# Chunk decay totals taken from the suffix-sum matmul, moved by DMA and transposed on the tensor engine

A Trainium2 kernel in raw Bass, reviewed for correctness before it was run.

## The reference

~~~python
import jax, jax.numpy as jnp
from jax import lax
import numpy as np
D_MODEL = 1024
BATCH = 1
SEQ = 2048
DEPTH = 1
CHUNK = 64
EPS = 1e-6
GLA_HEADS = 4
GLA_DK = D_MODEL // 2 // GLA_HEADS
GLA_DV = D_MODEL // GLA_HEADS
GLA_RANK = 16
GLA_TAU = 16.0
SWA_HD = 64
SWA_HEADS = D_MODEL // SWA_HD
SWA_KV_HEADS = max(SWA_HEADS // 8, 1)
WINDOW = 128
WINDOW_CHUNKS = max(WINDOW // CHUNK, 1)
ROPE_THETA = 10000.0
GLA_QK = GLA_HEADS * GLA_DK
GLA_V = GLA_HEADS * GLA_DV
SWA_Q = SWA_HEADS * SWA_HD
SWA_KV = SWA_KV_HEADS * SWA_HD
SPLITS = (GLA_QK, GLA_QK, GLA_V, GLA_RANK, GLA_V, SWA_Q, SWA_KV, SWA_KV, SWA_Q, D_MODEL, D_MODEL)
D_IN = GLA_QK + GLA_QK + GLA_V + GLA_RANK + GLA_V + SWA_Q + SWA_KV + SWA_KV + SWA_Q + D_MODEL + D_MODEL
kernel_name = "hybrid_gla_swa_sink_gated_merge"
def rmsnorm(x, g):
    xf = x.astype(jnp.float32)
    y = xf * lax.rsqrt(jnp.mean(xf * xf, axis=-1, keepdims=True) + EPS)
    return (y * g.astype(jnp.float32)).astype(x.dtype)
def split_cols(t):
    out = []
    start = 0
    for w in SPLITS:
        out.append(t[..., start:start + w])
        start += w
    return out
def rope(x, positions):
    dh = x.shape[-1]
    half = dh // 2
    inv_freq = ROPE_THETA ** (-jnp.arange(half, dtype=jnp.float32) / half)
    ang = positions.astype(jnp.float32)[..., None] * inv_freq
    cos = jnp.cos(ang)[:, :, None, :]
    sin = jnp.sin(ang)[:, :, None, :]
    xf = x.astype(jnp.float32)
    x1, x2 = xf[..., :half], xf[..., half:]
    return jnp.concatenate([x1 * cos - x2 * sin, x2 * cos + x1 * sin], axis=-1).astype(x.dtype)
def gla_mixer(q, k, v, log_a):
    B, T, H, DK = q.shape
    DV = v.shape[-1]
    n_chunks = T // CHUNK
    def to_chunks(t):
        return jnp.moveaxis(t.astype(jnp.float32).reshape(B, n_chunks, CHUNK, H, t.shape[-1]), 1, 0)
    qc = to_chunks(q) * (DK ** -0.5)
    kc, vc, gc = to_chunks(k), to_chunks(v), to_chunks(log_a)
    def step(S, inp):
        q_, k_, v_, g_ = inp
        b = jnp.cumsum(g_, axis=1)
        b_last = b[:, -1]
        k_dec = k_ * jnp.exp(b_last[:, None] - b)
        S = S * jnp.exp(b_last)[..., None] + jnp.einsum('bchk,bchv->bhkv', k_dec, v_)
        o = jnp.einsum('bchk,bhkv->bchv', q_, S)
        return S, o
    S0 = jnp.zeros((B, H, DK, DV), jnp.float32)
    _, o = lax.scan(step, S0, (qc, kc, vc, gc))
    return jnp.moveaxis(o, 0, 1).reshape(B, T, H, DV)
def swa_sink_mixer(q, k, v, sinks):
    B, T, H, Dh = q.shape
    KV = k.shape[2]
    G = H // KV
    n_chunks = T // CHUNK
    qc = q.astype(jnp.float32).reshape(B, n_chunks, CHUNK, KV, G, Dh)
    kc = k.astype(jnp.float32).reshape(B, n_chunks, CHUNK, KV, Dh)
    vc = v.astype(jnp.float32).reshape(B, n_chunks, CHUNK, KV, Dh)
    def band(t):
        shifted = [jnp.pad(t, ((0, 0), (j, 0), (0, 0), (0, 0), (0, 0)))[:, :n_chunks]
                   for j in range(WINDOW_CHUNKS - 1, -1, -1)]
        return jnp.concatenate(shifted, axis=2)
    kb, vb = band(kc), band(vc)
    key_chunk = jnp.arange(n_chunks)[:, None] - jnp.arange(WINDOW_CHUNKS - 1, -1, -1)[None, :]
    valid = jnp.repeat(key_chunk >= 0, CHUNK, axis=1)
    s = jnp.einsum('bnqkgd,bnskd->bnkgqs', qc, kb) * (Dh ** -0.5)
    s = jnp.where(valid[None, :, None, None, None, :], s, -jnp.inf)
    sink = jnp.broadcast_to(sinks.astype(jnp.float32).reshape(1, 1, KV, G, 1, 1), s.shape[:-1] + (1,))
    p = jax.nn.softmax(jnp.concatenate([s, sink], axis=-1), axis=-1)[..., :-1]
    o = jnp.einsum('bnkgqs,bnskd->bnqkgd', p, vb)
    return o.reshape(B, T, H, Dh)
def setup_inputs(seed: int = 0) -> dict:
    key = jax.random.key(seed)
    ks = jax.random.split(key, 16)
    f32 = jnp.float32
    x = jax.random.normal(ks[0], (BATCH, SEQ, D_MODEL), f32)
    offset = jax.random.randint(ks[1], (BATCH, 1), 0, 4096, dtype=jnp.int32)
    positions = (offset + jnp.arange(SEQ, dtype=jnp.int32)[None, :]).astype(jnp.int32)
    g_pre = 1.0 + 0.02 * jax.random.normal(ks[2], (DEPTH, D_MODEL), f32)
    w_in = jax.random.normal(ks[3], (DEPTH, D_MODEL, D_IN), f32) * D_MODEL ** -0.5
    w_decay_up = jax.random.normal(ks[4], (DEPTH, GLA_RANK, GLA_QK), f32) * GLA_RANK ** -0.5
    b_decay_up = 0.1 * jax.random.normal(ks[5], (DEPTH, GLA_QK), f32)
    g_gla = 1.0 + 0.02 * jax.random.normal(ks[6], (DEPTH, GLA_HEADS, GLA_DV), f32)
    attn_sinks = 0.5 * jax.random.normal(ks[7], (DEPTH, SWA_HEADS), f32)
    w_branch_gla = jax.random.normal(ks[8], (DEPTH, GLA_V, D_MODEL), f32) * GLA_V ** -0.5
    w_branch_swa = jax.random.normal(ks[9], (DEPTH, SWA_Q, D_MODEL), f32) * SWA_Q ** -0.5
    b_merge = 0.02 * jax.random.normal(ks[10], (DEPTH, 2 * D_MODEL), f32)
    w_out = jax.random.normal(ks[11], (DEPTH, D_MODEL, D_MODEL), f32) * D_MODEL ** -0.5
    g_post = 1.0 + 0.02 * jax.random.normal(ks[12], (DEPTH, D_MODEL), f32)
    return {"x": x, "positions": positions, "g_pre": g_pre, "w_in": w_in,
            "w_decay_up": w_decay_up, "b_decay_up": b_decay_up, "g_gla": g_gla,
            "attn_sinks": attn_sinks, "w_branch_gla": w_branch_gla, "w_branch_swa": w_branch_swa,
            "b_merge": b_merge, "w_out": w_out, "g_post": g_post}
def reference(x, positions, g_pre, w_in, w_decay_up, b_decay_up, g_gla, attn_sinks,
              w_branch_gla, w_branch_swa, b_merge, w_out, g_post):
    B, T, _ = x.shape
    for layer in range(DEPTH):
        h = rmsnorm(x, g_pre[layer])
        proj = jnp.einsum('btd,de->bte', h, w_in[layer])
        (q_a, k_a, v_a, lr_a, z_a, q_b, k_b, v_b, z_b, m_a, m_b) = split_cols(proj)
        decay_logit = jnp.einsum('btr,rk->btk', lr_a, w_decay_up[layer]) + b_decay_up[layer]
        log_a = jax.nn.log_sigmoid(decay_logit.astype(jnp.float32)) / GLA_TAU
        o_a = gla_mixer(q_a.reshape(B, T, GLA_HEADS, GLA_DK), k_a.reshape(B, T, GLA_HEADS, GLA_DK),
                        v_a.reshape(B, T, GLA_HEADS, GLA_DV), log_a.reshape(B, T, GLA_HEADS, GLA_DK))
        o_a = rmsnorm(o_a, g_gla[layer]).reshape(B, T, GLA_V).astype(x.dtype) * jax.nn.silu(z_a)
        y_a = jnp.einsum('bte,ed->btd', o_a, w_branch_gla[layer])
        qb = rope(q_b.reshape(B, T, SWA_HEADS, SWA_HD), positions)
        kb = rope(k_b.reshape(B, T, SWA_KV_HEADS, SWA_HD), positions)
        o_b = swa_sink_mixer(qb, kb, v_b.reshape(B, T, SWA_KV_HEADS, SWA_HD), attn_sinks[layer])
        o_b = o_b.reshape(B, T, SWA_Q).astype(x.dtype) * jax.nn.silu(z_b)
        y_b = jnp.einsum('bte,ed->btd', o_b, w_branch_swa[layer])
        gate_a = jax.nn.sigmoid(m_a + b_merge[layer, :D_MODEL])
        gate_b = jax.nn.sigmoid(m_b + b_merge[layer, D_MODEL:])
        y = gate_a * y_a + gate_b * y_b
        out = jnp.einsum('btd,de->bte', y, w_out[layer])
        x = x + rmsnorm(out, g_post[layer])
    return x
_drawn_inputs = setup_inputs
def setup_inputs(seed=0):
    import zlib
    import numpy as np
    out = dict(_drawn_inputs(seed))
    spreads = {}
    factors = {'g_gla': 3.944, 'attn_sinks': 8.0, 'b_merge': 8.0, 'g_post': 4.081}
    for name, (base, spread) in spreads.items():
        noise = np.random.default_rng([zlib.crc32(name.encode()), seed]).standard_normal(out[name].shape)
        drawn = base * np.exp(spread * noise) if base else spread * noise
        out[name] = __import__('jax').numpy.asarray(drawn.astype(out[name].dtype))
    for name, factor in factors.items():
        out[name] = (out[name] * factor).astype(out[name].dtype)
    return out
~~~

## The kernel before

This version passed the check below.

Parts that the change does not touch are left out, as marked.

~~~python
import numpy as np
import concourse.bass as bass
from concourse import mybir
from contextlib import ExitStack
P = 128
D = 1024
SEQ = 2048
TB = 512
NB = SEQ // TB
NT = TB // P
KD = D // P
CW = 256
HEADS_A, DK, DV = 4, 128, 256
CH = 64
HD = 64
GH = 8
RANK = 16
TAU = 16.0
EPS = 1e-6
NEG = -1e30
CHUNKS = ([("lr", 0), ("qA", 0), ("vA", 0), ("kA", 0), ("vA", 1), ("qA", 1), ("vA", 2), ("kA", 1),
           ("vA", 3), ("zA", 0), ("zA", 1), ("zA", 2), ("kvB", 0), ("qB", 0), ("qB", 1), ("zA", 3),
# ... lines 23 to 27 left out
NC = len(CHUNKS)
TOKEN_MAJOR = ("kA", "vA", "kvB", "qB", "out")
UNITS = [(2 * c + j, kind, idx, j) for c, (kind, idx) in enumerate(CHUNKS) for j in range(2)
         if not (kind == "lr" and j)]
NU = len(UNITS)
SLOTS = 2 * NC
UNIT_AT = {u: (kind, idx, j) for u, kind, idx, j in UNITS}
FREED_BY_ACT = [u for u, kind, _, _ in UNITS if kind in ("lr", "qA", "mA", "mB", "out")]
FREED_BY_DVE = [u for u, kind, _, _ in UNITS if kind not in ("lr", "qA", "mA", "mB", "out")]
SCRATCH_USERS = [u for u, kind, _, _ in UNITS if kind in ("kA", "zA", "zB", "kvB", "qB")]
NEWTON = 3
NPB = 3
DVE_HALVES = [(2, 0), (2, 1), (13, 1), (NC + 1, 1)]
POOL_HALVES = [(c, half) for c in range(2, NC + 2) for half in range(2) if (c, half) not in DVE_HALVES]
UNIT_LIST = [u for u, _, _, _ in UNITS]
# ... lines 43 to 52 left out
Z_UNITS = of_kind("zA", "zB")
V_UNITS, Q_UNITS, K_UNITS = of_kind("vA"), of_kind("qA"), of_kind("kA")
M_UNITS, YB_UNITS = of_kind("mA", "mB"), of_kind("yB")
ROPE_UNITS = of_kind("kvB", "qB")
OUT_UNITS = of_kind("out")
LOGITS = {3: (0, 1), 5: (2, 3)}
LOGIT_BANK = [0, 3, 4, 0]
SUFFIX = {5: (0, 1), 7: (2, 3)}
SUFFIX_BANK = [1, 3, 1, 3]
UPD = {8 + n: n for n in range(16)}
READ = {9 + n: n for n in range(16)}
OTR = {u: e for e, u in enumerate(of_kind("zA"))}
OTR_BANK = [3, 4, 3, 4, 3, 4, 2, 3]
KTR = 28
QTR = {32 + 3 * s: s for s in range(8)}
SCORE = {33 + 3 * s: s for s in range(8)}
PTR = {35 + 3 * s: s for s in range(8)}
PV = {36 + 3 * s: s for s in range(8)}
Y_SPLIT = {u + 1: (e,) for e, u in enumerate(YB_UNITS[:-1])}
Y_SPLIT[YB_UNITS[-1]] = (KD - 2, KD - 1)
XSTAT = {66 + t: t for t in range(NT)}
XRSTD = 70
XNORM = {71 + t: t for t in range(NT)}
XTR = {76 + g: (2 * g, 2 * g + 1) for g in range(4)}
def two_pi_parts(n):
    rest, parts = 2 * np.pi, []
    for _ in range(n - 1):
        unit = 2.0 ** (np.floor(np.log2(abs(rest))) - 6)
        part = float(np.round(rest / unit) * unit)
        parts.append(part)
        rest -= part
    return parts + [float(np.float32(rest))]
CONST_COLS = dict(ident=128, later=128, chunk_of=2, bias_row=1, one=1,
                  half_pi=1, inv_freq=32)
def const_array():
    c = {k: np.zeros((P, n), np.float32) for k, n in CONST_COLS.items()}
    r = np.arange(P)
    c["ident"][r, r] = 1
    c["later"][:] = (r[:, None] > r[None, :]) & (r[:, None] // CH == r[None, :] // CH)
    c["chunk_of"][r, r // CH] = 1
    c["bias_row"][2 * RANK] = 1
    c["one"][:] = 1
    c["half_pi"][:] = np.pi / 2
    c["inv_freq"][:] = (10000.0 ** (-np.arange(HD // 2) / (HD // 2))).astype(np.float32)
    return np.concatenate(list(c.values()), axis=1)
class Count:
    def __init__(self, sem, per_block, unit=1, done_before=0):
        self.sem, self.per, self.unit, self.done_before = sem, per_block, unit, done_before
    def credit(self, eng):
# ... lines 102 to 105 left out
def build(nc, x, w, w_decay, pos, cols, sinks, gpost, consts, out):
    f32, f32r, i32 = mybir.dt.float32, mybir.dt.float32r, mybir.dt.int32
    ALU, ACT, AX = mybir.AluOpType, mybir.ActivationFunctionType, mybir.AxisListType
    ds = bass.ds
    with ExitStack() as ctx:
        place = {"at": (nc.sbuf_base + 31) // 32 * 32}
        def region(nbytes):
            at = place["at"]
            place["at"] = at + nbytes
            return at
        def tile(name, shape, dt=f32, at=None):
            nbytes = 4 * int(np.prod(shape[1:]))
            return nc.alloc_sbuf_tensor_at(name, list(shape), dt,
# ... lines 119 to 139 left out
        y_hi = tile("y_hi", [P, KD, TB], f32r, at)
        y_lo = tile("y_lo", [P, KD, TB], f32r, at + 16 * K1)
        at = region(KD * TB * 4)
        oa = tile("oa", [P, NT, D], f32, at)
        y_sum = tile("y_sum", [P, KD, TB], f32, at)
        rows = tile("rows", [P, NT, D], f32, at)
        at = region(16 * K1)
        decay_w = tile("decay_w", [P, NT, HEADS_A * DK], f32, at)
        s_mid = tile("s_mid", [P, DV], f32, at + 12 * K1)
        soft1 = tile("soft1", [P, TB], f32, at + 14 * K1)
        k_rope = tile("k_rope", [P, NT, 2, 2, HD], f32, at)
        prob = [tile(f"prob{s}", [P, GH, P], f32, at + 4 * K1 * s) for s in range(2)]
        prob_t = tile("prob_t", [P, GH, P], f32, at + 8 * K1)
        q_t = [tile(f"q_t{s}", [P, NT, P], f32, at + (12 + 2 * s) * K1) for s in range(2)]
        x_in = tile("x_in", [P, NT, D], f32, at)
        at = region(8 * K1)
        gate = [tile(f"gate{s}", [P, TB], f32, at + 2 * K1 * s) for s in range(4)]
        soft = [tile("soft0", [P, TB], f32, at), soft1]
        log_a = [tile(f"log_a{s}", [P, TB], f32, at + (2 + 2 * s) * K1) for s in range(2)]
        lr_t = tile("lr_t", [P, TB], f32, at + 6 * K1)
        at = region(8 * K1)
        scratch = [[tile(f"scratch{s}{j}", [P, TB], f32, at + (4 * s + 2 * j) * K1) for j in range(2)]
                   for s in range(2)]
        pos_i = tile("pos_i", [P, NB * NT], i32, at + 6 * K1)
        pos_f = tile("pos_f", [P, NB * NT], f32, at + 7 * K1)
        state = tile("state", [P, HEADS_A, DV])
        k_odd = tile("k_odd", [P, 2, NT, P])
        k_even = tile("k_even", [P, 2, NT, P])
        v_odd = tile("v_odd", [P, NT, P])
        v_even = tile("v_even", [P, NT, P])
        cos = tile("cos", [P, NB * NT, HD // 2])
        sin = tile("sin", [P, NB * NT, HD // 2])
        gpost_sb = tile("gpost_sb", [P, D])
        wdecay_sb = tile("wdecay_sb", [64, HEADS_A * DK])
        const_sb = tile("const_sb", [P, sum(CONST_COLS.values())])
        cols_sb = tile("cols_sb", [P, 32])
        later_r = tile("later_r", [P, P], f32r)
        half_bm = tile("half_bm", [P, 16])
        quarter_g = tile("quarter_g", [P, 8])
        sink_sb = tile("sink_sb", [P, 16])
        no_chunk = tile("no_chunk", [P, 4, CH])
        decay_s = tile("decay_s", [P, NT, HEADS_A, 2])
        top = [tile(f"top{s}", [P, GH]) for s in range(2)]
        sink_e = [tile(f"sink_e{s}", [P, GH]) for s in range(2)]
        den = [tile(f"den{s}", [P, GH]) for s in range(2)]
        x_stat = tile("row_stat", [P, NT, 2, 6])
        x_sm = tile("row_terms", [P, 10, NT])
        o_stat = [tile(f"out_stat{j}", [P, 2, 2, 6]) for j in range(2)]
        o_sm = [tile(f"out_terms{j}", [P, 10, 2]) for j in range(2)]
        a_stat = tile("head_stat", [P, NT, 1, 6])
        a_sm = tile("head_terms", [P, 10, NT])
# ... lines 191 to 196 left out
        pu = [ctx.enter_context(nc.psum_tensor(f"pu{b}", [P, TB], f32)) for b in range(NPB)]
        pm = [ctx.enter_context(nc.psum_tensor(f"pm{b}", [P, TB], f32)) for b in range(5)]
        def count(name, per, unit=1, done_before=0):
            return Count(ctx.enter_context(nc.semaphore(name)), per, unit, done_before)
        def plain(name):
            return ctx.enter_context(nc.semaphore(name))
        const_in = plain("const_in")
        raw_in = [count(f"raw_in{h}", NC, 16, 2) for h in range(2)]
        x_in_ok = count("x_in_ok", NT, 16)
        x_res_ok = count("x_res_ok", NT, 16)
        stored = count("stored", NT, 16, NT)
        unit_done = count("unit_done", NU)
        logits_ok = count("logits_ok", NT)
        suffix_ok = count("suffix_ok", NT)
        upd_ok = count("upd_ok", 16)
        read_ok = count("read_ok", 16)
        otr_ok = count("otr_ok", KD)
        ktr_ok = count("ktr_ok", 2)
        qtr_ok = count("qtr_ok", 8)
        score_ok = count("score_ok", 8)
        ptr_ok = count("ptr_ok", 8)
        pv_ok = count("pv_ok", 8)
        xtr_ok = count("xtr_ok", KD, done_before=KD)
        w_hi_ok = count("w_hi_ok", 2 * NC, done_before=4)
        freed_act = count("freed_act", len(FREED_BY_ACT))
        act_seq = count("act_seq", NT)
        la_hi_ok = count("la_hi_ok", NT)
        softplus_ok = count("softplus_ok", NT)
        decay_ok = count("decay_ok", NT + 1)
        v_hi_ok = count("v_hi_ok", len(V_UNITS))
        kd_hi_ok = count("kd_hi_ok", len(K_UNITS))
        oa_ok = count("oa_ok", 16)
        z_tanh_ok = count("z_tanh_ok", len(Z_UNITS))
        g_hi_ok = count("g_hi_ok", len(Z_UNITS))
        k_odd_ok = count("k_odd_ok", 2)
        q_t_ok = count("q_t_ok", 8)
        p_exp_ok = count("p_exp_ok", 16)
# ... lines 234 to 244 left out
        RSTD_LINKS = 4 + 2 + 3 * NEWTON
        ROW_LINKS = 1 + RSTD_LINKS
# ... lines 247 to 263 left out
        o_dve_ok = count("o_dve_ok", 2)
        h_lo_ok = count("h_lo_ok", KD, done_before=KD)
        prep_ok = plain("prep_ok")
        x_rstd_ok = plain("x_rstd_ok")
        w_lo_ok = count("w_lo_ok", len(POOL_HALVES), done_before=3)
        scratch_free = count("scratch_free", len(SCRATCH_USERS))
        y_lo_ok = count("y_lo_ok", KD)
        o_pool_ok = count("o_pool_ok", 2)
        zeroed = plain("zeroed")
        ACT_COUNTS = [la_hi_ok, w_hi_ok, freed_act, act_seq, softplus_ok, decay_ok, v_hi_ok, kd_hi_ok,
                      oa_ok, z_tanh_ok, g_hi_ok, k_odd_ok, q_t_ok, p_exp_ok,
                      pt_even_ok, ob_ok, y_hi_ok, h_hi_ok]
        DVE_COUNTS = [la_lo_ok, w_lo_dve_ok, freed_dve, dve_seq, abs_ok, log_a_ok, state_ok, oa_norm_ok, gated_ok,
                      k_even_ok, v_even_ok, shift_ok, sink_d_ok, p_norm_ok, pt_odd_ok,
                      x_norm_ok, y_sum_ok, o_scaled_ok, o_dve_ok, h_lo_ok]
        PE_COUNTS = [unit_done, logits_ok, suffix_ok, upd_ok, read_ok, otr_ok, ktr_ok, qtr_ok,
                     score_ok, ptr_ok, pv_ok, xtr_ok]
        POOL_COUNTS = [w_lo_ok, scratch_free, y_lo_ok, o_pool_ok, stored]
        SP_COUNTS = raw_in + [x_in_ok, x_res_ok]
        def w_half_no(c, half):
            return 2 * c + half - 3
        def lo_part(c, half):
            made = (c + NC if c < 2 else c, half)
            halves, owner = (DVE_HALVES, w_lo_dve_ok) if made in DVE_HALVES else (POOL_HALVES, w_lo_ok)
            return owner, halves.index(made) + 1 - (len(halves) if c < 2 else 0)
# ... lines 289 to 292 left out
        def _(sp):
# ... lines 294 to 311 left out
            with sp.Fori(0, NB) as i:
                for c in range(2, NC + 2):
# ... lines 314 to 320 left out
                    if c == 39:
                        sp.wait_ge(unit_done.sem, unit_done.at(i, unit_no(75)))
                        load_x(x_res, i * TB, x_res_ok)
            for c in raw_in + [x_in_ok, x_res_ok, stored]:
                sp.wait_ge(c.sem, c.at(NB - 1, c.per))
        @block.tensor
        def _(pe):
# ... lines 328 to 332 left out
            def x_transpose(i, k):
                if k >= 4:
                    pe.wait_ge(h_lo_ok.sem, h_lo_ok.at(i, k - 3))
                for t in range(NT):
                    last = tr(pm[k % 4][:, t * P:(t + 1) * P], x_in[:, t, k * P:(k + 1) * P], cs["ident"])
                last.then_inc(xtr_ok.sem, 1)
            def unit(i, u):
                kind, idx, j = UNIT_AT[u]
# ... lines 341 to 378 left out
                else:
                    for k in range(KD):
                        for n, (b, a) in enumerate(passes(wh, wl, a_hi, a_lo)):
                            last = mm(bank[:, :], b[:, k, j * P:(j + 1) * P], a[:, k, :],
                                      start=(k == 0 and n == 0), stop=(k == KD - 1 and n == 2))
                last.then_inc(unit_done.sem, 1)
            def logits(i, t):
                pe.wait_ge(freed_act.sem, freed_act.at(i, 1))
                if t == 3:
                    pe.wait_ge(log_a_ok.sem, log_a_ok.at(i, 1))
                mm(pm[LOGIT_BANK[t]][:, :], lr_t[0:64, t * P:(t + 1) * P], wdecay_sb[:, :],
                   start=True, stop=True).then_inc(logits_ok.sem, 1)
            def suffix(i, t):
                pe.wait_ge(la_lo_ok.sem, la_lo_ok.at(i, t + 1))
                if t >= 2:
                    pe.wait_ge(decay_ok.sem, decay_ok.at(i, t - 1))
                g = log_a[t % 2]
                for m, a in enumerate((la_hi, la_lo)):
                    mm(pm[SUFFIX_BANK[t]][:, :], later_r[:, :], a[t % 2][:, :], start=(m == 0), stop=(m == 1))
                for h in range(HEADS_A):
                    o = (t * HEADS_A + h) * 2
                    last = mm(pm[2][:, o:o + 2], g[:, h * DK:(h + 1) * DK], cs["chunk_of"],
                              start=True, stop=True)
                last.then_inc(suffix_ok.sem, 1)
            def update(i, n):
                h, t = divmod(n, NT)
                if t % 2 == 0:
                    pe.wait_ge(freed_dve.sem, freed_dve.at(i, dve_no(V_UNITS[2 * h + t // 2])))
                    pe.wait_ge(scratch_free.sem, scratch_free.at(i, scratch_no(K_UNITS[2 * (h // 2) + t // 2])))
                if n == 0:
                    pe.wait_ge(decay_ok.sem, decay_ok.at(i, NT + 1))
                else:
                    pe.wait_ge(state_ok.sem, state_ok.at(i, 2 * n))
                for m, (a, b) in enumerate(passes(kd_hi, kd_lo, v_hi[h % 2], v_lo[h % 2])):
                    for c in range(2):
                        r = slice(c * CH, (c + 1) * CH)
                        last = mm(pm[c][:, 0:DV], a[r, t, (h % 2) * DK:(h % 2 + 1) * DK], b[r, t, :],
                                  start=(m == 0), stop=(m == 2))
                last.then_inc(upd_ok.sem, 1)
            def read_state(i, n):
                h, t = divmod(n, NT)
                pe.wait_ge(state_ok.sem, state_ok.at(i, 2 * n + 2))
                if t == 0:
                    pe.wait_ge(freed_act.sem, freed_act.at(i, act_no(Q_UNITS[h])))
                if n:
                    pe.wait_ge(oa_ok.sem, oa_ok.at(i, n))
                for c, s in enumerate((s_mid[:, :], state[:, h, :])):
                    tok = slice(t * P + c * CH, t * P + (c + 1) * CH)
                    last = mm(pm[2][c * CH:(c + 1) * CH, 0:DV], q_a[h // 2][:, h % 2, tok], s,
                              start=True, stop=True)
                last.then_inc(read_ok.sem, 1)
            def o_transpose(i, e):
                pe.wait_ge(oa_norm_ok.sem, oa_norm_ok.at(i, NT * (e // 2 + 1)))
# ... lines 432 to 435 left out
                for t in range(NT):
                    last = tr(pm[OTR_BANK[e]][:, t * P:(t + 1) * P], oa[:, t, e * P:(e + 1) * P],
                              cs["ident"])
                last.then_inc(otr_ok.sem, 1)
            def k_transpose(i):
                pe.wait_ge(scratch_free.sem, scratch_free.at(i, scratch_no(25)))
                pe.wait_ge(state_ok.sem, state_ok.at(i, 32))
                for g in range(2):
                    for t in range(NT):
                        last = tr(pm[g][:, t * P:(t + 1) * P],
                                  k_rope[:, t, g, :, :].rearrange("p a b -> p (a b)"), cs["ident"])
                    last.then_inc(ktr_ok.sem, 1)
            def q_transpose(i, s):
                g, t = divmod(s, NT)
# ... lines 450 to 455 left out
                for e in range(4):
                    last = tr(pm[4][:, e * P:(e + 1) * P],
                              q_rope[:, t, (4 * g + e) * P:(4 * g + e + 1) * P], cs["ident"])
                last.then_inc(qtr_ok.sem, 1)
            def scores_wait(i, s):
                pe.wait_ge(q_t_ok.sem, q_t_ok.at(i, s + 1))
                if s == 0:
                    pe.wait_ge(k_even_ok.sem, k_even_ok.at(i, 3))
                    pe.wait_ge(k_odd_ok.sem, k_odd_ok.at(i, 2))
                    pe.wait_ge(gated_ok.sem, gated_ok.at(i, 7))
                    mm(pm[1][:, 0:2], cs["ident"], cs["chunk_of"], start=True, stop=True)
                else:
                    pe.wait_ge(pt_even_ok.sem, pt_even_ok.at(i, s))
                    pe.wait_ge(pt_odd_ok.sem, pt_odd_ok.at(i, s))
            def scores(i, s):
                g, t = divmod(s, NT)
                q = q_t[s % 2]
                for e in range(4):
                    for par in range(2):
                        dims = slice(par * HD, (par + 1) * HD)
                        for c, keys in enumerate((k_even, k_odd)):
                            rows_ = slice(c * CH, (c + 1) * CH)
                            last = mm(pm[1 + par][rows_, e * P:(e + 1) * P],
                                      q[dims, e, rows_], keys[dims, g, t, :],
                                      start=True, stop=True)
                last.then_inc(score_ok.sem, 1)
            def p_transpose(i, s):
                pe.wait_ge(p_norm_ok.sem, p_norm_ok.at(i, s + 1))
                for hh in range(GH):
                    last = tr(pm[1 + hh // 4][:, (hh % 4) * P:(hh % 4 + 1) * P],
                              prob[s % 2][:, hh, :], cs["ident"])
                last.then_inc(ptr_ok.sem, 1)
            def p_times_v(i, s):
                g, t = divmod(s, NT)
# ... lines 490 to 496 left out
                for c, v in enumerate((v_even, v_odd)):
                    for par in range(2):
                        o = pm[3][par * HD:(par + 1) * HD, :].rearrange("p (e q) -> p e q", e=4)
                        last = mm(o[:, :, c * CH:(c + 1) * CH], v[:, t, g * HD:(g + 1) * HD],
                                  prob_t[:, par * 4:(par + 1) * 4, c * CH:(c + 1) * CH],
                                  start=True, stop=True)
                last.then_inc(pv_ok.sem, 1)
            pe.wait_ge(const_in, 48)
            pe.wait_ge(x_norm_ok.sem, x_norm_ok.at(-1, NT))
# ... lines 506 to 511 left out
            with pe.Fori(0, NB) as i:
                for u in range(SLOTS):
                    if u in LOGITS:
                        for t in LOGITS[u]:
                            logits(i, t)
                    if u in SUFFIX:
                        for t in SUFFIX[u]:
                            suffix(i, t)
                    if u in UPD:
                        update(i, UPD[u])
                    if u in READ:
                        read_state(i, READ[u])
                    if u in OTR:
                        o_transpose(i, OTR[u])
                    if u == KTR:
                        k_transpose(i)
                    if u in PTR:
                        p_transpose(i, PTR[u])
                    if u in QTR:
                        q_transpose(i, QTR[u])
# ... lines 532 to 546 left out
        def _(act):
            for c in ACT_COUNTS:
                c.credit(act)
            A = nc.scalar.activation
            seq = {"n": 0}
            def link(i, ins):
                seq["n"] += 1
                ins.then_inc(act_seq.sem, 1)
                act.wait_ge(act_seq.sem, act_seq.at(i, seq["n"]))
            def split_w(i, c, half):
                act.wait_ge(raw_in[half].sem, raw_in[half].at(i, c - 1))
                act.wait_ge(unit_done.sem, unit_done.at(i, unit_no(2 * c - 3) if c > 2 else c - 1))
                ks = slice(half * (KD // 2), (half + 1) * (KD // 2))
                A(w_hi[c % 2][:, ks, :], w_raw[half][:, :, :], ACT.Copy).then_inc(w_hi_ok.sem, 1)
            def x_split(i, k):
                act.wait_ge(xtr_ok.sem, xtr_ok.at(i, k + 1))
# ... lines 563 to 574 left out
            act.wait_ge(const_in, 48)
            A(later_r[:, :], cs["later"], ACT.Copy).then_inc(later_ok, 1)
            for k in range(KD):
                x_split(-1, k)
                if k % 4 == 3:
                    split_w(-1, NC + 1, k // 4)
            act.wait_ge(prep_ok, ROPE_PREP)
            A(sin[:, :, :].rearrange("p a b -> p (a b)"), ang[:, :], ACT.Sin).then_inc(trig_ok, 1)
            A(cos[:, :, :].rearrange("p a b -> p (a b)"), r_abs[:, :], ACT.Sin, scale=-1.0,
              bias=cs["half_pi"]).then_inc(trig_ok, 1)
            with act.Fori(0, NB) as i:
                seq["n"] = 0
                for u in range(SLOTS):
                    if u >= 2:
                        split_w(i, u // 2 + 1, u % 2)
                    if u in LOGITS:
                        for t in LOGITS[u]:
                            act.wait_ge(abs_ok.sem, abs_ok.at(i, t + 1))
                            link(i, A(soft[t % 2][:, :], soft[t % 2][:, :], ACT.Exp, scale=-1.0))
                        for t in LOGITS[u]:
                            A(soft[t % 2][:, :], soft[t % 2][:, :], ACT.Ln, bias=cs["one"]) \
                                .then_inc(softplus_ok.sem, 1)
                        for t in LOGITS[u]:
                            act.wait_ge(log_a_ok.sem, log_a_ok.at(i, t + 1))
                            if t >= 2:
                                act.wait_ge(suffix_ok.sem, suffix_ok.at(i, t - 1))
                            A(la_hi[t % 2][:, :], log_a[t % 2][:, :], ACT.Copy).then_inc(la_hi_ok.sem, 1)
                    if u in SUFFIX:
                        for t in SUFFIX[u]:
                            act.wait_ge(suffix_ok.sem, suffix_ok.at(i, t + 1))
                            A(decay_w[:, t, :], pm[SUFFIX_BANK[t]][:, :], ACT.Exp, scale=1.0 / TAU) \
                                .then_inc(decay_ok.sem, 1)
                            if t == NT - 1:
                                A(decay_s[:, :, :, :].rearrange("p a b c -> p (a b c)"),
                                  pm[2][:, 0:NT * HEADS_A * 2], ACT.Exp, scale=1.0 / TAU) \
                                    .then_inc(decay_ok.sem, 1)
                    if u in READ:
                        h, t = divmod(READ[u], NT)
                        act.wait_ge(read_ok.sem, read_ok.at(i, READ[u] + 1))
                        if READ[u] == 0:
                            act.wait_ge(stored.sem, stored.at(i, 0))
                        A(oa[:, t, h * DV:(h + 1) * DV], pm[2][:, 0:DV], ACT.Copy).then_inc(oa_ok.sem, 1)
                    if u == KTR:
                        for g in range(2):
                            act.wait_ge(ktr_ok.sem, ktr_ok.at(i, g + 1))
                            if g == 0:
                                act.wait_ge(k_even_ok.sem, k_even_ok.at(i, 1))
# ... lines 622 to 629 left out
                    if u in QTR:
                        s = QTR[u]
                        act.wait_ge(qtr_ok.sem, qtr_ok.at(i, s + 1))
                        if s >= 2:
                            act.wait_ge(score_ok.sem, score_ok.at(i, s - 1))
                        A(q_t[s % 2][:, :, :].rearrange("p a b -> p (a b)"), pm[4][:, :], ACT.Copy) \
                            .then_inc(q_t_ok.sem, 1)
                    if u in PV:
# ... lines 638 to 640 left out
                        A(ob[:, 4 * g:4 * g + 4, t * P:(t + 1) * P],
                          pm[3][:, :].rearrange("p (e q) -> p e q", e=4), ACT.Copy).then_inc(ob_ok.sem, 1)
                    if u in SCORE:
                        s = SCORE[u]
                        act.wait_ge(shift_ok.sem, shift_ok.at(i, s + 1))
                        A(prob[s % 2][:, :, :], prob[s % 2][:, :, :], ACT.Exp).then_inc(p_exp_ok.sem, 1)
                        act.wait_ge(sink_d_ok.sem, sink_d_ok.at(i, s + 1))
                        A(sink_e[s % 2][:, :], sink_e[s % 2][:, :], ACT.Exp).then_inc(p_exp_ok.sem, 1)
                    if u in XTR:
                        for k in XTR[u]:
                            x_split(i, k)
                    if u - 1 in Z_UNITS:
                        _, idx, j = UNIT_AT[u - 1]
                        act.wait_ge(gated_ok.sem, gated_ok.at(i, Z_UNITS.index(u - 1) + 1))
                        A(g_hi[:, 2 * idx + j, :], scratch[SCRATCH_USERS.index(u - 1) % 2][0][:, :],
                          ACT.Copy).then_inc(g_hi_ok.sem, 1)
                    if u == SLOTS - 1:
                        for half in range(2):
                            split_w(i, NC + 1, half)
                    for e in Y_SPLIT.get(u, ()):
                        act.wait_ge(y_sum_ok.sem, y_sum_ok.at(i, e + 1))
                        A(y_hi[:, e, :], y_sum[:, e, :], ACT.Copy).then_inc(y_hi_ok.sem, 1)
                    if u not in UNIT_AT:
                        continue
# ... lines 665 to 668 left out
                    if kind != "kA" and kind not in ("yA", "yB", "kvB", "qB"):
                        act.wait_ge(unit_done.sem, unit_done.at(i, unit_no(u)))
                    if kind == "lr":
                        A(lr_t[0:64, :], bank[0:64, :], ACT.Identity, bias=cs["bias_row"][0:64, :]) \
                            .then_inc(freed_act.sem, 1)
                    elif kind == "vA":
                        A(v_hi[idx % 2][:, 2 * j:2 * j + 2, :].rearrange("p a b -> p (a b)"), bank[:, :],
                          ACT.Copy).then_inc(v_hi_ok.sem, 1)
                    elif kind == "qA":
                        A(q_a[idx][:, j, :], bank[:, :], ACT.Copy, scale=DK ** -0.5) \
                            .then_inc(freed_act.sem, 1)
                    elif kind == "kA":
                        act.wait_ge(freed_dve.sem, freed_dve.at(i, dve_no(u)))
                        if idx:
                            act.wait_ge(upd_ok.sem, upd_ok.at(i, 2 * (j + 1) + NT))
                        A(kd_hi[:, 2 * j:2 * j + 2, :].rearrange("p a b -> p (a b)"), pair[0][:, :],
                          ACT.Copy).then_inc(kd_hi_ok.sem, 1)
                    elif kind in ("zA", "zB"):
                        act.wait_ge(scratch_free.sem, scratch_free.at(i, scratch_no(u) - 2))
                        A(pair[0][:, :], bank[:, :], ACT.Tanh, scale=0.5).then_inc(z_tanh_ok.sem, 1)
                    elif kind in ("mA", "mB"):
                        m = M_UNITS.index(u)
# ... lines 691 to 694 left out
                        A(gate[m % 4][:, :], bank[:, :], ACT.Tanh, scale=0.5,
                          bias=half_bm[:, m:m + 1]).then_inc(freed_act.sem, 1)
                    elif kind == "out":
                        if u == OUT_UNITS[0]:
                            act.wait_ge(y_lo_ok.sem, y_lo_ok.at(i, KD))
                        A(rows[:, 2 * j:2 * j + 2, idx * CW:(idx + 1) * CW],
                          bank[:, :].rearrange("p (a b) -> p a b", a=2), ACT.Copy) \
                            .then_inc(freed_act.sem, 1)
            assert seq["n"] == act_seq.per, seq
        @block.vector
        def _(dve):
            for c in DVE_COUNTS:
                c.credit(dve)
            V = nc.vector
# ... lines 709 to 713 left out
            def split_w(i, c, half):
                if (c, half) not in DVE_HALVES:
                    return
                dve.wait_ge(w_hi_ok.sem, w_hi_ok.at(i, w_half_no(c, half)))
                ks = slice(half * (KD // 2), (half + 1) * (KD // 2))
                V.tensor_tensor(w_lo[c % 2][:, ks, :], w_raw[half][:, :, :], as_f32(w_hi[c % 2][:, ks, :]),
# ... lines 720 to 765 left out
            def step(ins):
                prep["n"] += 1
                ins.then_inc(prep_ok, 1)
                dve.wait_ge(prep_ok, prep["n"])
            def whole_turns(scale):
                step(V.tensor_scalar(turns[:, :], ang[:, :], float(1 / (2 * np.pi * scale)), magic,
                                     ALU.mult, ALU.add))
# ... lines 773 to 826 left out
            with dve.Fori(0, NB) as i:
                seq["n"] = 0
                for u in range(SLOTS):
# ... lines 830 to 834 left out
                    if u in LOGITS:
                        for t in LOGITS[u]:
                            logit = pm[LOGIT_BANK[t]]
                            dve.wait_ge(logits_ok.sem, logits_ok.at(i, t + 1))
                            if t >= 2:
                                dve.wait_ge(log_a_ok.sem, log_a_ok.at(i, t - 1))
# ... lines 841 to 843 left out
                        for t in LOGITS[u]:
                            dve.wait_ge(softplus_ok.sem, softplus_ok.at(i, t + 1))
                            if t >= 2:
                                dve.wait_ge(suffix_ok.sem, suffix_ok.at(i, t - 1))
                            V.scalar_tensor_tensor(log_a[t % 2][:, :], pm[LOGIT_BANK[t]][:, :], 0.0,
                                                   soft[t % 2][:, :], ALU.min, ALU.subtract) \
                                .then_inc(log_a_ok.sem, 1)
                        for t in LOGITS[u]:
                            dve.wait_ge(la_hi_ok.sem, la_hi_ok.at(i, t + 1))
                            V.tensor_tensor(la_lo[t % 2][:, :], log_a[t % 2][:, :],
                                            as_f32(la_hi[t % 2][:, :]), ALU.subtract) \
                                .then_inc(la_lo_ok.sem, 1)
                    if u in UPD:
                        n = UPD[u]
                        h, t = divmod(n, NT)
                        dve.wait_ge(upd_ok.sem, upd_ok.at(i, n + 1))
                        if n == 0:
                            dve.wait_ge(decay_ok.sem, decay_ok.at(i, NT + 1))
                        dve.wait_ge(read_ok.sem, read_ok.at(i, n))
                        V.scalar_tensor_tensor(s_mid[:, :], state[:, h, :], decay_s[:, t, h, 0:1],
                                               pm[0][:, 0:DV], ALU.mult, ALU.add).then_inc(state_ok.sem, 1)
                        dve.wait_ge(state_ok.sem, state_ok.at(i, 2 * n + 1))
                        V.scalar_tensor_tensor(state[:, h, :], s_mid[:, :], decay_s[:, t, h, 1:2],
                                               pm[1][:, 0:DV], ALU.mult, ALU.add).then_inc(state_ok.sem, 1)
                    if u - 1 in READ:
                        h, t = divmod(READ[u - 1], NT)
                        dve.wait_ge(oa_ok.sem, oa_ok.at(i, READ[u - 1] + 1))
                        ins = V.bn_stats(a_stat[:, t, 0, :], oa[:, t, h * DV:(h + 1) * DV])
                        if t == NT - 1:
                            link(i, ins)
                            row_mean(i, a_stat, a_sm, DV)
                            row_rstd(i, a_sm)
# ... lines 876 to 879 left out
                    if u == KTR:
                        V.tensor_copy(k_even[:, :, 0, CH:P], k_odd[:, :, NT - 1, CH:P]) \
                            .then_inc(k_even_ok.sem, 1)
                        dve.wait_ge(k_odd_ok.sem, k_odd_ok.at(i, 2))
                        V.tensor_copy(k_even[:, :, :, 0:CH], k_odd[:, :, :, 0:CH]).then_inc(k_even_ok.sem, 1)
                        V.tensor_copy(k_even[:, :, 1:NT, CH:P], k_odd[:, :, 0:NT - 1, CH:P]) \
                            .then_inc(k_even_ok.sem, 1)
# ... lines 887 to 944 left out
                    if u - 1 in Z_UNITS:
# ... lines 946 to 949 left out
                        if kind == "zA":
                            dve.wait_ge(otr_ok.sem, otr_ok.at(i, e + 1))
                            V.scalar_tensor_tensor(pair[0][:, :], pm[OTR_BANK[e]][:, :], quarter_g[:, e:e + 1],
                                                   pair[0][:, :], ALU.mult, ALU.mult) \
# ... lines 954 to 965 left out
                    if kind == "vA":
                        dve.wait_ge(v_hi_ok.sem, v_hi_ok.at(i, V_UNITS.index(u) + 1))
                        hi = v_hi[idx % 2][:, 2 * j:2 * j + 2, :].rearrange("p a b -> p (a b)")
                        V.tensor_tensor(v_lo[idx % 2][:, 2 * j:2 * j + 2, :].rearrange("p a b -> p (a b)"),
                                        bank[:, :], as_f32(hi), ALU.subtract).then_inc(free, 1)
                    elif kind == "kA":
                        dve.wait_ge(unit_done.sem, unit_done.at(i, unit_no(u)))
                        dve.wait_ge(decay_ok.sem, decay_ok.at(i, 2 * j + 2))
                        dve.wait_ge(scratch_free.sem, scratch_free.at(i, scratch_no(u) - 2))
                        V.tensor_tensor(pair[0][:, :].rearrange("p (a b) -> p a b", a=2),
# ... lines 976 to 982 left out
                    elif kind == "yA":
                        e = 2 * idx + j
                        dve.wait_ge(freed_act.sem, freed_act.at(i, act_no(u - 2)))
                        dve.wait_ge(unit_done.sem, unit_done.at(i, unit_no(u)))
                        V.scalar_tensor_tensor(y_sum[:, e, :], gate[e % 4][:, :], 1.0, bank[:, :],
# ... lines 988 to 1031 left out
        def _(pool):
            for c in POOL_COUNTS:
                c.credit(pool)
            G = nc.gpsimd
            TT = G.tensor_tensor
# ... lines 1037 to 1122 left out
ROPE_PREP = 2 + 2 * (2 + 6) + 2
INS = ["x", "w", "w_decay", "pos", "cols", "sinks", "gpost", "consts"]
def kernel(x, positions, g_pre, w_in, w_decay_up, b_decay_up, g_gla, attn_sinks,
# ... lines 1126 to 1140 left out
    w_decay[:2 * RANK] = np.tile(np.asarray(w_decay_up)[0], (2, 1))
# ... lines 1142 to 1152 left out
    args = [nc.dram_tensor(f"in_{n}", arrays[n].shape, mybir.dt.from_np(arrays[n].dtype),
                           kind="ExternalInput").ap() for n in INS]
    out = nc.dram_tensor("out_y", (SEQ, D), mybir.dt.float32, kind="ExternalOutput").ap()
# ... lines 1156 to 1159 left out
~~~

## The change

The change removes the small fp32 matmuls that summed each chunk's log decays. The `later` matrix now also yields the chunk total in the last row of each chunk. ACT copies the suffix result to SBUF, a DMA gathers rows 63 and 127 of each token tile into `totals`, and four small PE transposes put the totals in `pm[2]` for one Exp into `decay_s`. A per-partition scale `tau`, zero on the last rows, keeps `decay_w` equal to 1 there.

~~~diff
--- before.py
+++ after.py
@@ -81,16 +81,17 @@
         part = float(np.round(rest / unit) * unit)
         parts.append(part)
         rest -= part
     return parts + [float(np.float32(rest))]
-CONST_COLS = dict(ident=128, later=128, chunk_of=2, bias_row=1, one=1,
+CONST_COLS = dict(ident=128, later=128, tau=1, bias_row=1, one=1,
                   half_pi=1, inv_freq=32)
 def const_array():
     c = {k: np.zeros((P, n), np.float32) for k, n in CONST_COLS.items()}
     r = np.arange(P)
     c["ident"][r, r] = 1
-    c["later"][:] = (r[:, None] > r[None, :]) & (r[:, None] // CH == r[None, :] // CH)
-    c["chunk_of"][r, r // CH] = 1
+    last = r % CH == CH - 1
+    c["later"][:] = ((r[:, None] > r[None, :]) | last[None, :]) & (r[:, None] // CH == r[None, :] // CH)
+    c["tau"][:, 0] = np.where(last, 0, 1 / TAU)
     c["bias_row"][2 * RANK] = 1
     c["one"][:] = 1
     c["half_pi"][:] = np.pi / 2
     c["inv_freq"][:] = (10000.0 ** (-np.arange(HD // 2) / (HD // 2))).astype(np.float32)
@@ -145,8 +146,9 @@
         rows = tile("rows", [P, NT, D], f32, at)
         at = region(16 * K1)
         decay_w = tile("decay_w", [P, NT, HEADS_A * DK], f32, at)
         s_mid = tile("s_mid", [P, DV], f32, at + 12 * K1)
+        totals = tile("totals", [NT * 2, HEADS_A * DK], f32, at + 8 * K1)
         soft1 = tile("soft1", [P, TB], f32, at + 14 * K1)
         k_rope = tile("k_rope", [P, NT, 2, 2, HD], f32, at)
         prob = [tile(f"prob{s}", [P, GH, P], f32, at + 4 * K1 * s) for s in range(2)]
         prob_t = tile("prob_t", [P, GH, P], f32, at + 8 * K1)
@@ -159,8 +161,9 @@
         lr_t = tile("lr_t", [P, TB], f32, at + 6 * K1)
         at = region(8 * K1)
         scratch = [[tile(f"scratch{s}{j}", [P, TB], f32, at + (4 * s + 2 * j) * K1) for j in range(2)]
                    for s in range(2)]
+        sums = [scratch[s][1] for s in range(2)]
         pos_i = tile("pos_i", [P, NB * NT], i32, at + 6 * K1)
         pos_f = tile("pos_f", [P, NB * NT], f32, at + 7 * K1)
         state = tile("state", [P, HEADS_A, DV])
         k_odd = tile("k_odd", [P, 2, NT, P])
@@ -177,9 +180,9 @@
         half_bm = tile("half_bm", [P, 16])
         quarter_g = tile("quarter_g", [P, 8])
         sink_sb = tile("sink_sb", [P, 16])
         no_chunk = tile("no_chunk", [P, 4, CH])
-        decay_s = tile("decay_s", [P, NT, HEADS_A, 2])
+        decay_s = tile("decay_s", [P, HEADS_A, NT, 2])
         top = [tile(f"top{s}", [P, GH]) for s in range(2)]
         sink_e = [tile(f"sink_e{s}", [P, GH]) for s in range(2)]
         den = [tile(f"den{s}", [P, GH]) for s in range(2)]
         x_stat = tile("row_stat", [P, NT, 2, 6])
@@ -203,12 +206,14 @@
         const_in = plain("const_in")
         raw_in = [count(f"raw_in{h}", NC, 16, 2) for h in range(2)]
         x_in_ok = count("x_in_ok", NT, 16)
         x_res_ok = count("x_res_ok", NT, 16)
+        totals_in = count("totals_in", NT, 16)
         stored = count("stored", NT, 16, NT)
         unit_done = count("unit_done", NU)
         logits_ok = count("logits_ok", NT)
         suffix_ok = count("suffix_ok", NT)
+        totals_ok = count("totals_ok", 1)
         upd_ok = count("upd_ok", 16)
         read_ok = count("read_ok", 16)
         otr_ok = count("otr_ok", KD)
         ktr_ok = count("ktr_ok", 2)
@@ -220,8 +225,9 @@
         w_hi_ok = count("w_hi_ok", 2 * NC, done_before=4)
         freed_act = count("freed_act", len(FREED_BY_ACT))
         act_seq = count("act_seq", NT)
         la_hi_ok = count("la_hi_ok", NT)
+        sums_ok = count("sums_ok", NT)
         softplus_ok = count("softplus_ok", NT)
         decay_ok = count("decay_ok", NT + 1)
         v_hi_ok = count("v_hi_ok", len(V_UNITS))
         kd_hi_ok = count("kd_hi_ok", len(K_UNITS))
@@ -269,15 +275,15 @@
         scratch_free = count("scratch_free", len(SCRATCH_USERS))
         y_lo_ok = count("y_lo_ok", KD)
         o_pool_ok = count("o_pool_ok", 2)
         zeroed = plain("zeroed")
-        ACT_COUNTS = [la_hi_ok, w_hi_ok, freed_act, act_seq, softplus_ok, decay_ok, v_hi_ok, kd_hi_ok,
+        ACT_COUNTS = [totals_in, la_hi_ok, sums_ok, w_hi_ok, freed_act, act_seq, softplus_ok, decay_ok, v_hi_ok, kd_hi_ok,
                       oa_ok, z_tanh_ok, g_hi_ok, k_odd_ok, q_t_ok, p_exp_ok,
                       pt_even_ok, ob_ok, y_hi_ok, h_hi_ok]
         DVE_COUNTS = [la_lo_ok, w_lo_dve_ok, freed_dve, dve_seq, abs_ok, log_a_ok, state_ok, oa_norm_ok, gated_ok,
                       k_even_ok, v_even_ok, shift_ok, sink_d_ok, p_norm_ok, pt_odd_ok,
                       x_norm_ok, y_sum_ok, o_scaled_ok, o_dve_ok, h_lo_ok]
-        PE_COUNTS = [unit_done, logits_ok, suffix_ok, upd_ok, read_ok, otr_ok, ktr_ok, qtr_ok,
+        PE_COUNTS = [unit_done, logits_ok, suffix_ok, totals_ok, upd_ok, read_ok, otr_ok, ktr_ok, qtr_ok,
                      score_ok, ptr_ok, pv_ok, xtr_ok]
         POOL_COUNTS = [w_lo_ok, scratch_free, y_lo_ok, o_pool_ok, stored]
         SP_COUNTS = raw_in + [x_in_ok, x_res_ok]
         def w_half_no(c, half):
@@ -391,23 +397,26 @@
             def suffix(i, t):
                 pe.wait_ge(la_lo_ok.sem, la_lo_ok.at(i, t + 1))
                 if t >= 2:
                     pe.wait_ge(decay_ok.sem, decay_ok.at(i, t - 1))
-                g = log_a[t % 2]
+                    pe.wait_ge(sums_ok.sem, sums_ok.at(i, t - 1))
                 for m, a in enumerate((la_hi, la_lo)):
-                    mm(pm[SUFFIX_BANK[t]][:, :], later_r[:, :], a[t % 2][:, :], start=(m == 0), stop=(m == 1))
+                    last = mm(pm[SUFFIX_BANK[t]][:, :], later_r[:, :], a[t % 2][:, :],
+                              start=(m == 0), stop=(m == 1))
+                last.then_inc(suffix_ok.sem, 1)
+            def totals_transpose(i):
+                pe.wait_ge(totals_in.sem, totals_in.at(i, NT))
                 for h in range(HEADS_A):
-                    o = (t * HEADS_A + h) * 2
-                    last = mm(pm[2][:, o:o + 2], g[:, h * DK:(h + 1) * DK], cs["chunk_of"],
-                              start=True, stop=True)
-                last.then_inc(suffix_ok.sem, 1)
+                    last = tr(pm[2][:, h * 2 * NT:(h + 1) * 2 * NT], totals[:, h * DK:(h + 1) * DK],
+                              cs["ident"][0:2 * NT, 0:2 * NT])
+                last.then_inc(totals_ok.sem, 1)
             def update(i, n):
                 h, t = divmod(n, NT)
                 if t % 2 == 0:
                     pe.wait_ge(freed_dve.sem, freed_dve.at(i, dve_no(V_UNITS[2 * h + t // 2])))
                     pe.wait_ge(scratch_free.sem, scratch_free.at(i, scratch_no(K_UNITS[2 * (h // 2) + t // 2])))
                 if n == 0:
-                    pe.wait_ge(decay_ok.sem, decay_ok.at(i, NT + 1))
+                    pe.wait_ge(decay_ok.sem, decay_ok.at(i, NT))
                 else:
                     pe.wait_ge(state_ok.sem, state_ok.at(i, 2 * n))
                 for m, (a, b) in enumerate(passes(kd_hi, kd_lo, v_hi[h % 2], v_lo[h % 2])):
                     for c in range(2):
@@ -462,9 +471,9 @@
                 if s == 0:
                     pe.wait_ge(k_even_ok.sem, k_even_ok.at(i, 3))
                     pe.wait_ge(k_odd_ok.sem, k_odd_ok.at(i, 2))
                     pe.wait_ge(gated_ok.sem, gated_ok.at(i, 7))
-                    mm(pm[1][:, 0:2], cs["ident"], cs["chunk_of"], start=True, stop=True)
+                    mm(pm[1][:, 0:2], cs["ident"], cs["ident"][:, 0:2], start=True, stop=True)
                 else:
                     pe.wait_ge(pt_even_ok.sem, pt_even_ok.at(i, s))
                     pe.wait_ge(pt_odd_ok.sem, pt_odd_ok.at(i, s))
             def scores(i, s):
@@ -518,8 +527,10 @@
                         for t in SUFFIX[u]:
                             suffix(i, t)
                     if u in UPD:
                         update(i, UPD[u])
+                        if UPD[u] == 0:
+                            totals_transpose(i)
                     if u in READ:
                         read_state(i, READ[u])
                     if u in OTR:
                         o_transpose(i, OTR[u])
@@ -584,10 +595,25 @@
               bias=cs["half_pi"]).then_inc(trig_ok, 1)
             with act.Fori(0, NB) as i:
                 seq["n"] = 0
                 for u in range(SLOTS):
+                    if u in SUFFIX:
+                        for t in SUFFIX[u]:
+                            act.wait_ge(suffix_ok.sem, suffix_ok.at(i, t + 1))
+                            if t >= 2:
+                                act.wait_ge(totals_in.sem, totals_in.at(i, t - 1))
+                            A(sums[t % 2][:, :], pm[SUFFIX_BANK[t]][:, :], ACT.Copy).then_inc(sums_ok.sem, 1)
+                            act.wait_ge(sums_ok.sem, sums_ok.at(i, t + 1))
+                            act.dma_start(totals[2 * t:2 * t + 2, :], sums[t % 2][CH - 1:P:CH, :]) \
+                                .then_inc(totals_in.sem, 16)
+                            A(decay_w[:, t, :], pm[SUFFIX_BANK[t]][:, :], ACT.Exp, scale=cs["tau"]) \
+                                .then_inc(decay_ok.sem, 1)
                     if u >= 2:
                         split_w(i, u // 2 + 1, u % 2)
+                    if u in UPD and UPD[u] == 0:
+                        act.wait_ge(totals_ok.sem, totals_ok.at(i, 1))
+                        A(decay_s[:, :, :, :].rearrange("p a b c -> p (a b c)"),
+                          pm[2][:, 0:NT * HEADS_A * 2], ACT.Exp, scale=1.0 / TAU).then_inc(decay_ok.sem, 1)
                     if u in LOGITS:
                         for t in LOGITS[u]:
                             act.wait_ge(abs_ok.sem, abs_ok.at(i, t + 1))
                             link(i, A(soft[t % 2][:, :], soft[t % 2][:, :], ACT.Exp, scale=-1.0))
@@ -598,17 +624,8 @@
                             act.wait_ge(log_a_ok.sem, log_a_ok.at(i, t + 1))
                             if t >= 2:
                                 act.wait_ge(suffix_ok.sem, suffix_ok.at(i, t - 1))
                             A(la_hi[t % 2][:, :], log_a[t % 2][:, :], ACT.Copy).then_inc(la_hi_ok.sem, 1)
-                    if u in SUFFIX:
-                        for t in SUFFIX[u]:
-                            act.wait_ge(suffix_ok.sem, suffix_ok.at(i, t + 1))
-                            A(decay_w[:, t, :], pm[SUFFIX_BANK[t]][:, :], ACT.Exp, scale=1.0 / TAU) \
-                                .then_inc(decay_ok.sem, 1)
-                            if t == NT - 1:
-                                A(decay_s[:, :, :, :].rearrange("p a b c -> p (a b c)"),
-                                  pm[2][:, 0:NT * HEADS_A * 2], ACT.Exp, scale=1.0 / TAU) \
-                                    .then_inc(decay_ok.sem, 1)
                     if u in READ:
                         h, t = divmod(READ[u], NT)
                         act.wait_ge(read_ok.sem, read_ok.at(i, READ[u] + 1))
                         if READ[u] == 0:
@@ -859,12 +876,12 @@
                         dve.wait_ge(upd_ok.sem, upd_ok.at(i, n + 1))
                         if n == 0:
                             dve.wait_ge(decay_ok.sem, decay_ok.at(i, NT + 1))
                         dve.wait_ge(read_ok.sem, read_ok.at(i, n))
-                        V.scalar_tensor_tensor(s_mid[:, :], state[:, h, :], decay_s[:, t, h, 0:1],
+                        V.scalar_tensor_tensor(s_mid[:, :], state[:, h, :], decay_s[:, h, t, 0:1],
                                                pm[0][:, 0:DV], ALU.mult, ALU.add).then_inc(state_ok.sem, 1)
                         dve.wait_ge(state_ok.sem, state_ok.at(i, 2 * n + 1))
-                        V.scalar_tensor_tensor(state[:, h, :], s_mid[:, :], decay_s[:, t, h, 1:2],
+                        V.scalar_tensor_tensor(state[:, h, :], s_mid[:, :], decay_s[:, h, t, 1:2],
                                                pm[1][:, 0:DV], ALU.mult, ALU.add).then_inc(state_ok.sem, 1)
                     if u - 1 in READ:
                         h, t = divmod(READ[u - 1], NT)
                         dve.wait_ge(oa_ok.sem, oa_ok.at(i, READ[u - 1] + 1))
~~~

## The check

The check is the build for the chip, then a run in the instruction-level simulator with its race detector on. The run must end, and the outputs must be finite and agree with the reference within bounds. The ways it can end:

A. it passes
B. a data race: two accesses to the same memory (SBUF, PSUM or DRAM) that nothing orders, a PSUM bank conflict among them
C. a semaphore race: a wait that different increments can meet, or an increment or clear that is not ordered with a wait and can change what the wait sees
D. deadlock or hang: instructions wait on each other for ever, whether the build finds the cycle, the simulator stops, or the run times out
E. NaN or inf turns up in an output or on the way
F. wrong values: finite, but they differ from the reference by more than the check allows
G. a read of memory that was never written or still holds another tile's data, or an access out of bounds
H. the build refuses the kernel: no space, an operand or instruction that the hardware rules do not allow, or a check of the builder such as low-precision accumulation
I. the chip stops the program with an error

## The review, before the run

**Values and layout.** Column 63 or 127 of `later` now selects its whole chunk, so suffix rows 63 and 127 hold the totals. The scale `cs["tau"]` is 0 there, so Exp gives 1, as before. `totals` row 2t+c, transposed per head, lands in `pm[2]` column 8h+2t+c. This matches `decay_s` as `[P, HEADS_A, NT, 2]` and the reads `decay_s[:, h, t, 0:1]` and `1:2`. The hi/lo f32r sum is accurate enough. Safe.

**Shapes.** The slice `CH - 1:P:CH` is 63:128:64, two partitions stepped through dim 0. Four DMAs fill all eight rows of `totals`. Each transpose takes [8,128] to [128,8] with an 8x8 identity. The visible uses of `chunk_of` are replaced. A small risk remains in the stepped partition slice and in omitted lines.

**PSUM.** Suffix banks 1 and 3 are read twice by ACT, and `decay_ok` follows the second read. `suffix(2)` and `suffix(3)` wait for it. `update(0)` waits for `decay_ok.at(i, NT)`, which covers bank 1. `la_lo_ok` at 4 covers DVE's read of bank 0. For `pm[2]`, `totals_ok` orders the transposes before the Exp. `read_state(0)` waits on `state_ok`, which DVE raises only after `decay_ok` at NT+1. Safe.

**`totals` memory.** It lies at 8K to 10K of the region, clear of `decay_w` (0 to 8K), `s_mid` (12K) and `soft1` (14K). It overlaps `x_in`, whose last PE reads ACT observes through `xtr_ok` in `x_split`. The next trip's DMA follows ACT's wait on `totals_ok`. `prob_t` comes much later, after PE has passed the transposes. Safe.

**`sums` memory.** It aliases `scratch[s][1]`. The kA units in slots 6 and 7 visibly use `pair[0]` only. Rope users of the previous trip are covered by the later z units' `scratch_free` waits on ACT. `pos_i` and `pos_f` are dead after `prep_ok`. The copy-to-DMA order is closed by `sums_ok.at(i, t + 1)`.

**Deadlock.** In slot 5 ACT needs `suffix(0)` and `suffix(1)`, which depend on slot-3 work. In slot 7 it needs `suffix(2)` and `suffix(3)`, which depend on slot-5 work and unit 6. In slot 8 it needs `totals_ok`, after `update(0)`, which needs units 4 and 6. No cycle found.

**Least trusted: `totals_in` before `sums` is reused.** The four DMAs of a trip increment one semaphore by 16 each. In slot 5, t=0 reads `sums[0]` and t=1 reads `sums[1]`. Both DMAs are issued with no wait on `totals_in` between them.

In slot 7, t=2 executes `act.wait_ge(totals_in.sem, totals_in.at(i, t - 1))`, that is base+16, and then overwrites `sums[0]`. Up to 32 increments are outstanding by then. Sixteen of them can be a mixture of the two DMAs, or all come from t=1, while t=0 is still reading. At t=3 the wait is base+32 with t=0, t=1 and t=2 possibly in flight, so DMA t=1 is not proved finished either.

The Trainium skill's page "DMA: Bandwidth & Descriptors" says DMAs are not completed in order even from one issuing engine. It advises one semaphore per in-flight slot, because a shared one can meet an intermediate threshold early. Nothing else on ACT between slots 5 and 7 proves DMA t=0 complete; `sums_ok` covers only the Copy.

The kernel already keeps `raw_in` as one semaphore per half buffer. By contrast PE's wait `totals_in.at(i, NT)` needs all 64 increments and is sound. Two semaphores, indexed by t % 2, would make the reuse wait exact. The open doubt is whether the detector takes same-queue DMAs as ordered.

Chances: A 32%, B 8%, C 49%, D 2%, E 1%, F 2%, G 2%, H 4%, I 0%.

Forecast: C

## The result

The version failed with a semaphore race.

~~~text
SemaphoreRace: Activation (I-4834) waits for semaphore $105 totals_in >= 80, which can be met by Activation (I-4785) (incremented it to 80) and also by Activation (I-4790) (incremented it to 96): on hardware the wait may pass after either.
~~~

## The repair

A later version passed the same check. Against the failing version:

~~~diff
--- before.py
+++ after.py
@@ -399,18 +399,19 @@
                 if t >= 2:
                     pe.wait_ge(decay_ok.sem, decay_ok.at(i, t - 1))
                     pe.wait_ge(sums_ok.sem, sums_ok.at(i, t - 1))
                 for m, a in enumerate((la_hi, la_lo)):
                     last = mm(pm[SUFFIX_BANK[t]][:, :], later_r[:, :], a[t % 2][:, :],
                               start=(m == 0), stop=(m == 1))
                 last.then_inc(suffix_ok.sem, 1)
             def totals_transpose(i):
                 pe.wait_ge(totals_in.sem, totals_in.at(i, NT))
+                mm(pm[2][:, 0:2], cs["ident"], cs["ident"][:, 0:2], start=True, stop=True)
                 for h in range(HEADS_A):
                     last = tr(pm[2][:, h * 2 * NT:(h + 1) * 2 * NT], totals[:, h * DK:(h + 1) * DK],
                               cs["ident"][0:2 * NT, 0:2 * NT])
                 last.then_inc(totals_ok.sem, 1)
             def update(i, n):
                 h, t = divmod(n, NT)
                 if t % 2 == 0:
                     pe.wait_ge(freed_dve.sem, freed_dve.at(i, dve_no(V_UNITS[2 * h + t // 2])))
                     pe.wait_ge(scratch_free.sem, scratch_free.at(i, scratch_no(K_UNITS[2 * (h // 2) + t // 2])))
@@ -593,20 +594,20 @@
             A(sin[:, :, :].rearrange("p a b -> p (a b)"), ang[:, :], ACT.Sin).then_inc(trig_ok, 1)
             A(cos[:, :, :].rearrange("p a b -> p (a b)"), r_abs[:, :], ACT.Sin, scale=-1.0,
               bias=cs["half_pi"]).then_inc(trig_ok, 1)
             with act.Fori(0, NB) as i:
                 seq["n"] = 0
                 for u in range(SLOTS):
                     if u in SUFFIX:
                         for t in SUFFIX[u]:
                             act.wait_ge(suffix_ok.sem, suffix_ok.at(i, t + 1))
-                            if t >= 2:
-                                act.wait_ge(totals_in.sem, totals_in.at(i, t - 1))
+                            if t == 2:
+                                act.wait_ge(totals_in.sem, totals_in.at(i, 2))
                             A(sums[t % 2][:, :], pm[SUFFIX_BANK[t]][:, :], ACT.Copy).then_inc(sums_ok.sem, 1)
                             act.wait_ge(sums_ok.sem, sums_ok.at(i, t + 1))
                             act.dma_start(totals[2 * t:2 * t + 2, :], sums[t % 2][CH - 1:P:CH, :]) \
                                 .then_inc(totals_in.sem, 16)
                             A(decay_w[:, t, :], pm[SUFFIX_BANK[t]][:, :], ACT.Exp, scale=cs["tau"]) \
                                 .then_inc(decay_ok.sem, 1)
                     if u >= 2:
                         split_w(i, u // 2 + 1, u % 2)
                     if u in UPD and UPD[u] == 0:
~~~

## Which parts matter

Each of these was run through the same check:

- only the part of the repair at lines 408 to 408 (from `for h in range(HEADS_A):`) of the failing version: failed with a semaphore race, as before
- only the part of the repair at lines 602 to 603 (from `if t >= 2:`) of the failing version: passed the check

## Why

**The fault.** `totals_in = count("totals_in", NT, 16)` is one semaphore for four DMAs per trip, each adding 16. The staging buffers are two, `sums[t % 2]`. Before reusing one, ACT runs `act.wait_ge(totals_in.sem, totals_in.at(i, t - 1))`. That wait is meant to say that DMA t-2 has finished, but it only says that a certain number of increments has arrived.

**Order on ACT.** `SUFFIX = {5: (0, 1), 7: (2, 3)}`. In slot 5 ACT issues the DMA for t=0 and then the one for t=1. Between them it waits on `suffix_ok` and `sums_ok`, never on `totals_in`. In slot 7, t=2 waits for `at(i, 1)`, which is the trip's base plus 16. At that moment 32 increments may be outstanding.

**The numbers.** With 64 per trip, 80 is 64 + 16, so the base is 64 and the wait is the one for t=2. The only increments issued since the base are those of t=0 and t=1, which take the count to 80 and 96. These are the tool's I-4785 and I-4790. The wait can be passed on either DMA, so it does not show that the DMA of t=0 has finished reading `sums[0]`.

The lines that define `credit` and `at` are left out. A base of 64 fits the first trip if `credit` adds one trip's worth. The structure is the same in every trip, so the argument does not depend on which trip it was.

**The same flaw one step later.** At t=3 the old wait was for base + 32 while t=0, t=1 and t=2 could all have been in flight. The one message printed is for t=2, so no message shown covers this one.

**What removes it.** The lines are `if t == 2:` and `act.wait_ge(totals_in.sem, totals_in.at(i, 2))`. At t=2 exactly two DMAs have been issued in the trip, so base + 32 is the full total and only the end of both can meet it. Both buffers are then free, so t=3 needs no wait of its own.

PE's wait for `at(i, NT)` is again the full total of 64. The next trip's first DMA follows ACT's wait on `totals_ok`, which PE raises after that full wait. Increments of two trips therefore never mix. This is a cure, not a way of quieting the check. The part at lines 602 to 603 alone passed.

**What has nothing to do with it.** The added `mm(pm[2][:, 0:2], cs["ident"], cs["ident"][:, 0:2], start=True, stop=True)` alone failed as before, and the version without it passed. It touches no semaphore. What it was added for is not settled by the runs.

## On a chip

Yes, it could do harm: the Trainium skill's page "DMA: Bandwidth & Descriptors" says an ACT-issued DMA on k engines gets 16 - k of its increments at once. By that page's rule a two-partition copy has k = 2, so the two DMAs give 28 before any data lands and the wait for 16 proves nothing. The Copy for t=2 could then overwrite `sums[0]` under a live read and give wrong decays; how often the DMA would still be reading two slots later is not shown.

## The review in hindsight

The review found the fault, the line and the letter. The deciding step was counting outstanding increments at the wait: "Both DMAs are issued with no wait on `totals_in` between them", then "Up to 32 increments are outstanding by then" against a threshold of base+16. It also set this against PE's wait for all 64, which it rightly called sound.

It left 32% on a pass and named as its open doubt "whether the detector takes same-queue DMAs as ordered". The page it cited denies completion order within one issuing engine on the chip, but says nothing of the detector, so the doubt was fair. One step was left out. With two partitions per copy, that page's rule also gives 14 early increments per DMA, so the threshold of 16 is met by two mere issues. Working that number out would have made the case for harm on a chip firmer, though it would not have settled how the detector counts.

Its proposed fix, two semaphores indexed by `t % 2`, was not run. The repair that passed keeps one semaphore and waits for the full total issued so far.

## What to carry to other kernels

When several DMAs share one completion semaphore, count at each wait how many increments, from any engine, can have been issued before it passes. Where no other wait orders those DMAs one after another, a threshold below that total can be met by a later DMA's increments, even one from the same engine. The repair waits for all DMAs in flight; the skill page advises a semaphore for each in-flight buffer. Check this whenever a double buffer is drained by DMAs issued in pairs.
